# A change to a kernel

A Trainium2 kernel in raw Bass. Each change is traced through the code before it is run; then its result is given, and at the end why.

## The inputs

From the reference program:

~~~python
D_MODEL = 1024
BATCH = 1
SEQ = 256
DEPTH = 2
CHUNK = 64
PE_DIM = 256
EPS = 1e-6
M_HEADS = 4
M_DK = 256
M_DV = 256
M_QK = M_HEADS * M_DK
M_V = M_HEADS * M_DV
CONV_K = 4
R_HEADS = 4
R_DK = 256
R_DV = 512
R_QK = R_HEADS * R_DK
R_V = R_HEADS * R_DV
ROPE_BASE = 10000.0
D_FF = 4 * D_MODEL
IN_SIZES = (M_QK, M_QK, M_V, M_V, M_HEADS, M_HEADS, R_QK, R_QK, R_V, R_V, D_MODEL, D_MODEL)
N_IN = M_QK * 2 + M_V * 2 + M_HEADS * 2 + R_QK * 2 + R_V * 2 + D_MODEL * 2
F_GATE_OFFSET = M_QK * 2 + M_V * 2 + M_HEADS
GLA_HEADS = 4
GLA_VW = D_MODEL // 2
GLA_DV = GLA_VW // GLA_HEADS
GLA_KW = GLA_VW // 2
GLA_DK = GLA_KW // GLA_HEADS
GLA_LORA = 16
GLA_TAU = 16.0
GLA_CHUNK = 64
RWKV_W = D_MODEL - GLA_VW
RWKV_HEAD = 64
RWKV_HEADS = RWKV_W // RWKV_HEAD
RWKV_W_LORA = 32
RWKV_A_LORA = 32
RWKV_G_LORA = 96
RWKV_LNX_EPS = 64e-5
ATT_HEADS = 8
ATT_HEAD = D_MODEL // ATT_HEADS
IDX_HEADS = 8
IDX_DIM = 64
TOPK_MAX = 256
Q_BLOCK = 128
ROPE_THETA = 10000.0
NEG = -1e30
def setup_inputs(seed=0):
    out = dict(first_inputs(seed))
    for name, value in second_inputs(seed + 1).items():
        if name != "x":
            out[name + "_2"] = value
    return out
def setup_inputs(seed=0):
    import zlib
    import numpy as np
    out = dict(_drawn_inputs(seed))
    spreads = {}
    factors = {'conv_b': 5.812,
     'norm3_g': 3.933,
     'gla_a_b_2': 4.439,
     'gla_norm_g_2': 4.668,
     'rwkv_w2_2': 8.0,
     'rwkv_a0_2': 3.334,
     'rwkv_lnx_g_2': 2.856,
     'rwkv_lnx_b_2': 5.013}
    for name, (base, spread) in spreads.items():
        noise = np.random.default_rng([zlib.crc32(name.encode()), seed]).standard_normal(out[name].shape)
        drawn = base * np.exp(spread * noise) if base else spread * noise
        out[name] = __import__('jax').numpy.asarray(drawn.astype(out[name].dtype))
    for name, factor in factors.items():
        out[name] = (out[name] * factor).astype(out[name].dtype)
    return out
~~~

## The kernel

This version passes the check below. Parts that the changes do not touch are left out, as marked.

~~~python
from contextlib import ExitStack
import numpy as np
import concourse.bass as bass
from concourse import mybir
F32 = mybir.dt.float32
F32R = mybir.dt.float32r
U32 = mybir.dt.uint32
ALU = mybir.AluOpType
ACT = mybir.ActivationFunctionType
AXX = mybir.AxisListType.X
P = 128
D = 1024
S = 256
# ... lines 14 to 16 left out
CW = 512
# ... lines 18 to 29 left out
CHUNK, TILE = {}, {}
# ... lines 31 to 33 left out
        CHUNK[_name, _i] = _c
# ... lines 35 to 41 left out
for _name, _n, _ in ORDER_A:
# ... lines 43 to 61 left out
T_H, T_YM, T_YR, T_MG, T_H2, T_H3 = 0, 4, 8, 16, 20, 24
# ... lines 63 to 95 left out
GT = 4
# ... lines 97 to 103 left out
SETS = 16
SET_GROUPS = GROUPS // SETS
SET_T = SET_GROUPS * GT
GATE_BANKS = (6, 7, 1, 2, 3)
# ... lines 108 to 165 left out
HALVES = tuple(slice(t * P, (t + 1) * P) for t in range(TT))
# ... lines 167 to 186 left out
ODD_ACT = steps("it", "index0", "index1", "qt0", "qt1", "qt2", "qt3", "E00", "E01", "E10", "E11", "C00", "C01", "C10", "C11")
# ... lines 188 to 216 left out
        self.act_hi = sb("act_hi", [P, KD, S], F32R)
        self.act_lo = sb("act_lo", [P, KD, S], F32R)
        self.ident_sb = sb("ident_sb", [P, P])
        self.ident = self.ident_sb[:, :]
        self.psum = [ctx.enter_context(nc.psum_tensor(f"bank{b}", [P, CW], F32)) for b in range(8)]
# ... lines 222 to 227 left out
def first_block(nc, ctx, m, x_in, rows, cols, bgate, p_t, w_pe, final_row, identity, consts_a):
    raw, w_hi, w_lo, x, act_hi, act_lo, ident, psum = m.raw, m.w_hi, m.w_lo, m.x, m.act_hi, m.act_lo, m.ident, m.psum
# ... lines 230 to 245 left out
    mix_hi = sb("mix_hi", [P, 16, S], F32R, memory)
    mix_lo = sb("mix_lo", [P, 16, S], F32R, memory)
# ... lines 248 to 330 left out
    def wait_read(eng, c, layer):
        by_act, count = TAKEN[c]
        if by_act:
            eng.wait_ge(read_act, count + layer * A_LAYER["read_act"])
        else:
            eng.wait_ge(read_dve, count + layer * A_LAYER["read_dve"])
    with nc.Block() as block:
        @block.sync
        def _(sp):
# ... lines 340 to 347 left out
        def _(pool):
            pool.dma_start(ident, identity).then_inc(ident_loaded, 16)
# ... lines 350 to 376 left out
        def _(pe):
            def mm3(dst, lh, ll, rh, rl, first, last):
# ... lines 379 to 384 stand in the diff
                    pe.wait_ge(lo_ready, base + (k + 1))
                    apart = half is not None and j == per - 1
                    for kk, t in [(n, t) for t in range(TT) for n in range(KB)] if apart else [(n, t) for n in range(KB) for t in range(TT)]:
                        ki = j * KB + kk
                        if ready is not None and t == 0:
                            ready(j, kk)
                        ts = slice(t * P, (t + 1) * P)
                        ws = slice(kk * CW, (kk + 1) * CW)
                        last = mm3(psum[2 * (c % 2) + t][:, :], hi[:, ki, ts], lo[:, ki, ts], w_hi[:, k % SPLIT, ws],
                                   w_lo[:, k % SPLIT, ws], ki == 0, ki == per * KB - 1)
                        if apart and t == 0 and kk == KB - 1:
                            last.then_inc(half, 1)
                    last.then_inc(tile_used, 1)
            def featured(base, k0, c, hi, lo, ready):
                for j in range(2):
                    k = k0 + j
                    pe.wait_ge(lo_ready, base + (k + 1))
                    for kk, f in [(kk, f) for f in range(4) for kk in range(KB)] if ready is None else [(kk, f) for kk in range(KB) for f in range(4)]:
                        if ready is not None and f == 0:
                            ready(j, kk)
# ... lines 405 to 408 left out
                        nc.tensor.matmul(dst, wh, hi[:, ki, :], start=ki == 0 and f % 2 == 0, stop=False)
                        nc.tensor.matmul(dst, wh, lo[:, ki, :], start=False, stop=False)
                        last = nc.tensor.matmul(dst, wl, hi[:, ki, :], start=False, stop=ki == KD - 1 and f % 2 == 1)
                    last.then_inc(tile_used, 1)
            def transposes(src, blocks, first=0):
                for b in range(first // 2, (first + blocks) // 2):
                    for k in (2 * b, 2 * b + 1):
                        for t in range(TT):
                            last = nc.tensor.transpose(psum[4 + b][:, (k % 2) * S + t * P:(k % 2) * S + (t + 1) * P],
                                                       src(k, t), ident)
                    last.then_inc(trans_done, 1)
            pe.wait_ge(ident_loaded, 16)
            for layer in range(LAYERS):
                base = layer * TILES_A
# ... lines 423 to 434 stand in the diff
                        if kk % 2 == 0:
                            pe.wait_ge(t_lo, first + (j * KB + kk) // 2 + 1 + layer * A_LAYER["t_lo"])
                    return wait
                def normed(i):
                    for t in range(TT):
                        pe.wait_ge(xn_ready, TT * i + t + 1 + layer * A_LAYER["xn_ready"])
                        for k in range(KD):
                            last = nc.tensor.transpose(psum[4 + k // 2][:, (k % 2) * S + t * P:(k % 2) * S + (t + 1) * P],
                                                       gate[:, t, k * P:(k + 1) * P], ident)
# ... lines 444 to 446 left out
                def input_gates(j, kk):
                    by_bank(T_H)(j, kk)
# ... lines 449 to 451 left out
                    for t in range(TT):
                        for k in range(KD):
                            ts = slice(t * P, (t + 1) * P)
                            last = mm3(psum[6][:, t * 8:t * 8 + 8], act_hi[:, k, ts], act_lo[:, k, ts], gw_hi[:, k, :],
                                       gw_lo[:, k, :], k == 0, k == KD - 1)
                    last.then_inc(gate_mm, 1)
                feat("mqk", 0, act_hi, act_lo, input_gates)
                if layer == 0:
                    pe.wait_ge(const_loaded, 16)
                pe.wait_ge(lf_ready, 1 + layer * A_LAYER["lf_ready"])
                lf = gl[:, 2, :, :]
# ... lines 463 to 474 stand in the diff
                                               ident[0:HEADS, 0:HEADS])
                last.then_inc(gate_mm, 1)
                for h in range(HEADS):
                    sel = cst("headsel")[0:HEADS, h * P:(h + 1) * P]
                    last = nc.tensor.matmul(psum[4 + h // 2][:, (h % 2) * S:(h % 2 + 1) * S], sel, mrow[:, :], start=True, stop=True)
# ... lines 480 to 487 stand in the diff
                            pe.wait_ge(y_read, HEADS * layer + h)
                        if h == 0:
                            wait_read(pe, v_chunk, layer)
                        w = weighed[:, h % 2, :]
                        nc.tensor.matmul(psum[6][:, 0:width], w[:, 0:P], values(0, h), start=True, stop=True)
                        nc.tensor.matmul(psum[7][:, 0:width], w[:, P:2 * P], values(0, h), start=True, stop=False)
                        nc.tensor.matmul(psum[7][:, 0:width], w[:, 2 * P:3 * P], values(1, h), start=False, stop=True).then_inc(y_done, 1)
                    def scores(h):
                        if h >= 2:
                            pe.wait_ge(weighed_ready, h0 + h - 1 + layer * A_LAYER["weighed_ready"])
                        bank = psum[4 + h % 2]
                        for d in range(2):
                            nc.tensor.matmul(bank[:, 0:S], qk_t[:, 8 + 2 * h + d, 0:P], qk_t[:, 2 * h + d, :], start=d == 0, stop=d == 1)
                        for d in range(2):
                            last = nc.tensor.matmul(bank[:, S:S + P], qk_t[:, 8 + 2 * h + d, P:S], qk_t[:, 2 * h + d, P:S],
                                                    start=d == 0, stop=d == 1)
                        last.then_inc(score_done, 1)
                    pe.wait_ge(qk_ready, 4 * (layer + 1))
                    scores(0)
                    scores(1)
                    between(0, 0)
                    outputs(0)
                    scores(2)
                    between(0, 1)
                    outputs(1)
                    scores(3)
# ... lines 514 to 529 stand in the diff
                for i in range(4):
# ... lines 531 to 538 stand in the diff
                nat("gr", 1, act_hi, act_lo)
                pe.wait_ge(t_lo, T_YR + 4 + layer * A_LAYER["t_lo"])
                transposes(lambda k, t: y[:, t, D + k * P:D + (k + 1) * P], KD)
                nat("br", 0, mix_hi, mix_lo, by_bank(T_YR))
                nat("br", 1, mix_hi, mix_lo, tiles=(0, 1, 2))
                pe.wait_ge(merged_ready, 1 + layer * A_LAYER["merged_ready"])
                transposes(lambda k, t: merged[:, t, k * P:(k + 1) * P], KB)
                nat("br", 1, mix_hi, mix_lo, tiles=(3,))
                nat("out", 0, mix_hi, mix_lo, by_bank(T_MG), tiles=(0,))
                pe.wait_ge(merged_ready, 2 + layer * A_LAYER["merged_ready"])
# ... lines 549 to 554 stand in the diff
                        feat(one, i, act_hi, act_lo, by_bank(T_H2) if half == 0 and i == 0 else None)
                    def up_half(j, kk):
                        if kk == 0:
# ... lines 558 to 563 stand in the diff
                for i in range(2):
                    for t in range(TT):
                        for k in range(2):
                            last = nc.tensor.matmul(psum[4 + 2 * i + t][:, :], pt_sb[:, k, t * P:(t + 1) * P],
# ... lines 568 to 573 stand in the diff
                act.wait_ge(raw_loaded[k % RAW], base * (16 // RAW) + 16 * (k // RAW + 1))
                if free:
# ... lines 576 to 593 left out
            for layer in range(LAYERS):
                base = layer * TILES_A
                def stream(name, i, left=0):
                    for j in range(PER_CHUNK[name] - left):
                        split_hi(base, TILE[name, i] + j + SPLIT)
                def taken(name, i):
                    act.wait_ge(tile_used, base + (TILE[name, i] + PER_CHUNK[name]))
                def norm(i):
# ... lines 602 to 609 left out
                    for b in range(KD // 2):
                        act.wait_ge(trans_done, first + b + 1 + layer * A_LAYER["trans_done"])
                        for k in (2 * b, 2 * b + 1):
                            ins = nc.scalar.activation(act_hi[:, k, :], psum[4 + b][:, (k % 2) * S:(k % 2 + 1) * S], ACT.Copy,
# ... lines 614 to 660 left out
                def gates(name, i, func, dst, src=None):
                    stream(name, i)
                    wait_read(act, CHUNK[name, i], layer)
# ... lines 664 to 684 left out
                def held_gate(i):
                    wait_read(act, CHUNK["rg", i], layer)
                    held = gate[:, :, i * CW:(i + 1) * CW]
                    do(nc.scalar.activation(held, held, ACT.Silu), gated)
                first_tile = TILE["rg", 0]
# ... lines 690 to 715 left out
                for half, (one, two) in enumerate((("ffa1", "ffa2"), ("ffb1", "ffb2"))):
                    for i in range(4):
                        stream(one, i)
                        taken(one, i)
                        if 4 * half + i >= 1:
                            act.wait_ge(ff_lo, 4 * half + i + layer * A_LAYER["ff_lo"])
# ... lines 722 to 725 left out
                        act.wait_ge(sq_ready, 4 * half + i + 1 + layer * A_LAYER["sq_ready"])
# ... lines 727 to 742 left out
        def _(dve):
# ... lines 744 to 749 left out
            for layer in range(LAYERS):
                base = layer * TILES_A
                def stream(name, i, left=0):
                    for j in range(PER_CHUNK[name] - left):
                        split_lo(base, TILE[name, i] + j + SPLIT)
# ... lines 755 to 827 left out
                for h in range(HEADS):
                    m = psum[4 + h // 2][:, (h % 2) * S:(h % 2 + 1) * S]
                    for b, t, masked in ((0, 0, 1), (1, 1, 0), (2, 1, 1)):
                        dst, src = decayed[:, h, b, :], m[:, t * P:(t + 1) * P]
# ... lines 832 to 841 left out
                        do(V.tensor_tensor(val_m[:, t, 2 * i:2 * i + 2, 0:MDV], psum[2 * (CHUNK["mv", i] % 2) + t][:, :].rearrange("p (h n) -> p h n", h=2),
                                           r.rearrange("p (h n) -> p h n", h=2), ALU.add), read_dve if t else None)
                def weigh(h0, h, scale, weights_of):
                    dve.wait_ge(score_done, h0 + h + 1 + layer * A_LAYER["score_done"])
                    if h >= 2:
                        dve.wait_ge(y_done, h0 + h - 1 + layer * A_LAYER["y_done"])
# ... lines 848 to 886 left out
                first_tile = TILE["mo", 0]
# ... lines 888 to 917 left out
                        do(V.tensor_tensor(merged[:, t, cs], psum[2 * (CHUNK["bm", i] % 2) + t][:, :], gate[:, t, cs], ALU.mult), read_dve if t else None)
                def rotate(i):
                    wait_read(dve, CHUNK["rqk", i], layer)
# ... lines 921 to 943 left out
                first_tile = TILE["rg", 0]
# ... lines 945 to 999 left out
                for half, (one, two) in enumerate((("ffa1", "ffa2"), ("ffb1", "ffb2"))):
                    for i in range(4):
                        stream(one, i)
                        wait_read(dve, CHUNK[one, i], layer)
                        do(V.tensor_tensor(conv[:, :, :], conv[:, :, :], conv[:, :, :], ALU.mult), sq_ready)
                        dve.wait_ge(ff_hi, 4 * half + i + 1 + layer * A_LAYER["ff_hi"])
# ... lines 1006 to 1037 left out
def second_block(nc, ctx, m, base, erows, ecols, lora_w, side_w, keys, ln_rows, consts_b, spill, out):
    raw, w_hi, w_lo, x, act_hi, act_lo, ident, psum = m.raw, m.w_hi, m.w_lo, m.x, m.act_hi, m.act_lo, m.ident, m.psum
# ... lines 1040 to 1114 left out
    nat = {"a": nat_of(cw), "b": nat_of(pm), "k": nat_of(pinv), "v": nat_of(sgw)}
# ... lines 1116 to 1147 left out
    pq, keys_sb = pairs_of(40, 4), pairs_of(44, 4)
# ... lines 1149 to 1180 left out
    before = {}
# ... lines 1182 to 1185 left out
        before[_k] = holder.get(buffer[_k])
# ... lines 1187 to 1191 left out
    act_own, dve_own = sem("b_act_own"), sem("b_dve_own")
# ... lines 1193 to 1211 left out
    odd_pe, odd_act, odd_dve = sem("odd_pe"), sem("odd_act"), sem("odd_dve")
    att_hi, att_lo = sem("att_hi"), sem("att_lo")
    ln_var, ln_std = sem("ln_var"), sem("ln_std")
    s_done, s_read = sem("s_done"), sem("s_read")
# ... lines 1216 to 1218 left out
    sel_t, ijg_ready = sem("sel_t"), sem("ijg_ready")
# ... lines 1220 to 1232 left out
    def wait_read(eng, c):
        by, count = READ_B[c]
        eng.wait_ge(read_act if by == "act" else read_dve, count)
# ... lines 1236 to 1240 left out
    def _(sp):
        def stream(first, end, source):
            for k in range(first, end):
                wait_lo(sp, k - RAW)
                sp.dma_start(raw[:, k % RAW, :], m.weights[source + k - first]).then_inc(raw_loaded[k % RAW], 16)
        at = base + RAW
        for layer in range(LAYERS):
# ... lines 1248 to 1269 left out
    def _(pool):
# ... lines 1271 to 1279 left out
        def lo(k):
# ... lines 1281 to 1283 left out
        for k in MIX_LO_BY_POOL:
            lo(base + k)
# ... lines 1286 to 1288 left out
        def peer_layer(layer):
            first, g0 = base + PEER_UV[layer], GROUPS * layer
            def weigh(g):
                pool.wait_ge(hot_eq, g0 + g + 1)
                at = hot_j[:, g % HOT, :, :]
                nc.gpsimd.tensor_tensor(at, at, ijg[:, 2, g * GT:(g + 1) * GT].unsqueeze(2).broadcast_to([P, GT, KEYS]), ALU.mult).then_inc(hot_ready, 1)
            for q in range(FIRST_GATED):
                if q in LO_BY_POOL:
                    lo(first + q)
            for g in range(HOT):
                weigh(g)
            for p in range(FIRST_GATED, LAST_GATED + 1):
                if p + 1 in LO_BY_POOL:
                    lo(first + p + 1)
# ... lines 1303 to 1316 left out
    def _(pe):
        mm = nc.tensor.matmul
# ... lines 1319 to 1324 stand in the diff
                wait_read(pe, c - 2)
            for j in tiles:
                k = k0 + j
                wait_lo(pe, k)
                apart = half is not None and j == 1
                for kk_, t in [(n, t) for t in range(TT) for n in range(KB)] if apart else [(n, t) for n in range(KB) for t in range(TT)]:
# ... lines 1331 to 1335 left out
                    mm(dst, act_hi[:, ki, HALVES[t]], w_hi[:, k % SPLIT, ws], start=ki == 0, stop=False)
                    mm(dst, act_hi[:, ki, HALVES[t]], w_lo[:, k % SPLIT, ws], start=False, stop=False)
                    last = mm(dst, act_lo[:, ki, HALVES[t]], w_hi[:, k % SPLIT, ws], start=False, stop=ki == KD - 1)
                    if apart and t == 0 and ki == KD - 1:
                        last.then_inc(half, 1)
                last.then_inc(tile_used, 1)
        def featured(name, i, split=None):
# ... lines 1343 to 1345 left out
            for j in range(2):
                k = k0 + j
                wait_lo(pe, k)
                for f in range(4):
                    for kk_ in range(KB):
# ... lines 1351 to 1355 left out
                        wh, wl = w_hi[:, k % SPLIT, ws], w_lo[:, k % SPLIT, ws]
                        mm(dst, wh, act_hi[:, ki, :], start=ki == 0 and f % 2 == 0, stop=False)
# ... lines 1358 to 1366 stand in the diff
                                               src[:, t, k * P:(k + 1) * P], ident)
                    if t == TT - 1 and k % 2:
                        last.then_inc(tr_done, 1)
# ... lines 1370 to 1373 left out
        for g in range(2):
            for k in range(KD):
                dst, ws = psum[4][:, g * S:(g + 1) * S], slice(g * P, (g + 1) * P)
                mm(dst, side_hi[:, k, ws], act_hi[:, k, :], start=k == 0 and g == 0, stop=False)
                mm(dst, side_hi[:, k, ws], act_lo[:, k, :], start=False, stop=False)
                last = mm(dst, side_lo[:, k, ws], act_hi[:, k, :], start=False, stop=k == KD - 1 and g == 1)
# ... lines 1380 to 1398 left out
        for t in range(TT):
            last = mm(psum[6 + t][:, :], side_t[G2[0], 0, HALVES[t]], lora[G2[0], G2[1]], start=True, stop=True)
# ... lines 1401 to 1404 left out
        for e in range(2):
            for t in range(TT):
                for g in range(GP):
                    es = slice(e * GDK, (e + 1) * GDK)
                    last = mm(psum[4 + e][:, (t * GP + g) * P:(t * GP + g + 1) * P], kin[es, g, HALVES[t]], qin[es, g, HALVES[t]],
                              start=True, stop=True)
        last.then_inc(even_pe, 1)
        for t in range(TT):
            for g in range(GP):
                last = nc.tensor.transpose(psum[6][:, (t * GP + g) * P:(t * GP + g + 1) * P], en[:, g, HALVES[t]], ident)
# ... lines 1415 to 1417 left out
        def by_act(step, t):
            pe.wait_ge(rw_act, TT * RW_ACT[step] - TT + t + 1)
# ... lines 1420 to 1425 stand in the diff
            for f in range(FT):
                last = mm(psum[4 + t][:, 2 * f:2 * f + 2], sq[:, f, HALVES[t]], cst("half"), start=True, stop=True)
# ... lines 1428 to 1438 left out
        for t in range(TT):
            by_dve("norm", t)
# ... lines 1441 to 1446 stand in the diff
                for c in range(CH):
                    if t or c:
                        mm(psum[6 + t][:, g * S:(g + 1) * S], qz[:, c, g, HALVES[t]], state[:, t * CH + c, g, :],
# ... lines 1450 to 1456 left out
        for t in range(TT):
            by_dve("tilde", t)
            for n, src in enumerate((ar[:, :, 0, HALVES[t]], bt[:, :, HALVES[t]], kt[:, :, HALVES[t]], rkv[:, 2, :, HALVES[t]])):
                if t and n == 2:
                    pe.wait_ge(even_act, EVEN_ACT["copied"])
                for f in range(FT):
                    last = nc.tensor.transpose(psum[4 * t + n][:, f * P:(f + 1) * P], src[:, f, :], ident)
            last.then_inc(rw_pe, 1)
        for t in range(TT):
            by_act("nat", t)
            for n, src in enumerate((bt, kt)):
                for f in range(FT):
                    for c in range(CH):
                        at = slice(t * P + c * CHUNK_T, t * P + (c + 1) * CHUNK_T)
                        for e in range(2):
                            es = slice(e * RN, (e + 1) * RN)
                            last = mm(psum[4 * t + 2 * n + e][chunks[c], f * P:(f + 1) * P], src[es, f, at], ar[es, f, :, at], start=True, stop=True)
# ... lines 1474 to 1479 stand in the diff
                    for cs in chunks:
                        last = mm(psum[4 * t][cs, hs], lrb[cs, t, e, f, 0, :], dd[cs, t, e, f, :], start=True, stop=True)
# ... lines 1482 to 1493 left out
        for t in range(TT):
            by_dve(f"d{LEVELS - 1}", t)
            for f in range(FT):
                for e in range(2):
                    hs, es = slice((2 * f + e) * RN, (2 * f + e + 1) * RN), slice(e * RN, (e + 1) * RN)
                    for c, cs in enumerate(chunks):
                        mm(psum[4 * t][cs, hs], lrk[cs, t, e, f, 0, :], nat["v"][cs, t, hs], start=True, stop=True)
                        last = mm(psum[4 * t + 2 + c][es, f * CHUNK_T:(f + 1) * CHUNK_T], nat["a"][cs, t, hs], dt_[cs, t, e, f, :],
# ... lines 1502 to 1510 left out
        def outer(t, c):
            for f in range(FT):
                fs = slice(f * P, (f + 1) * P)
                mm(psum[4 * t + 2 + c][:, fs], nat["k"][chunks[c], t, fs], nat["v"][chunks[c], t, fs], start=f == 0, stop=False)
        def direct(t):
            for f, e, hs in head_of:
                for cs in chunks:
                    mm(psum[4 * t][cs, hs], lrk[cs, t, e, f, 1, :], nat["v"][cs, t, hs], start=f == 0 and e == 0, stop=False)
# ... lines 1519 to 1524 left out
        for n in range(CHUNKS):
# ... lines 1526 to 1528 left out
            if n:
# ... lines 1530 to 1533 left out
                if n < CHUNKS - 1:
                    mm(grown[:, :], ident, s_all[:, n - 1, :, :].rearrange("p f s -> p (f s)"), start=False, stop=False)
                for f in range(FT):
# ... lines 1537 to 1542 stand in the diff
                    fs = slice(f * P, (f + 1) * P)
                    last = mm(grown[:, fs], nat["b"][cs, t, fs], uu[cs, t, fs], start=False, stop=f == FT - 1)
                last.then_inc(chain_pe, 1)
            for f, e, hs in head_of:
                last = mm(psum[4 * t][cs, hs], lrb[cs, t, e, f, 1, :], uu[cs, t, hs], start=False, stop=f == FT - 1 and e == 1)
            if c == CH - 1:
                last.then_inc(rw_pe, 1)
# ... lines 1550 to 1561 stand in the diff
            wait_read(pe, CHUNK_B[f"pq{layer}", 1])
            for t in range(TT):
                for h in range(PH):
                    last = mm(psum[4 * (1 - t) + h // 2][:, (h % 2) * 2 * KEYS:(h % 2 + 1) * 2 * KEYS], pq[:, h, HALVES[t]], keys_sb[:, h, :],
                              start=True, stop=True)
                last.then_inc(s_done, 1)
# ... lines 1568 to 1573 stand in the diff
                dst = psum[GATE_BANKS[g % len(GATE_BANKS)]][:, :].rearrange("p (j t) -> p j t", t=GT)
                for i in range(GT):
                    last = mm(dst[:, :, i], hot_i[:, g % HOT, i, :], hot_j[:, g % HOT, i, :], start=True, stop=True)
                last.then_inc(gates_done, 1)
            def hidden(p):
# ... lines 1579 to 1586 left out
                for jj in range(2):
                    dst = psum[4 + p % 2][:, jj * S:(jj + 1) * S]
                    for kk_ in range(KD):
                        ws = slice((2 * kk_ + jj) * P, (2 * kk_ + jj + 1) * P)
                        mm(dst, wh[:, ws], act_hi[:, kk_, :], start=kk_ == 0 and jj == 0, stop=False)
                        mm(dst, wh[:, ws], act_lo[:, kk_, :], start=False, stop=False)
                        last = mm(dst, wl[:, ws], act_hi[:, kk_, :], start=False, stop=kk_ == KD - 1 and jj == 1)
# ... lines 1594 to 1615 left out
            for p in range(HELD):
                hidden(p)
                if p == SELECTED:
                    for t in range(TT):
                        pe.wait_ge(sel_ready, 2 * layer + t + 1)
# ... lines 1621 to 1628 stand in the diff
            for p in range(HELD, EXPERT_PAIRS):
                hidden(p)
# ... lines 1631 to 1640 stand in the diff
                last = nc.tensor.transpose(psum[4 + h // 2][:, (h % 2) * S + t * P:(h % 2) * S + (t + 1) * P],
                                           qin_[:, t, h * P:(h + 1) * P], ident)
        for n, src in enumerate((kn, kid)):
            for t in range(TT):
                last = nc.tensor.transpose(psum[6 + n][:, t * P:(t + 1) * P], src[:, t, :], ident)
        last.then_inc(odd_pe, 1)
        pe.wait_ge(odd_act, ODD_ACT["it"])
        pe.wait_ge(odd_dve, ODD_DVE["kib"])
        for t in range(TT):
            if t:
                natural("oq", 0, (1,))
                pe.wait_ge(odd_act, ODD_ACT["index0"])
            n = (t + 1) * P
            for h in range(IH // 2):
                last = mm(psum[4 + h][:, 0:2 * n].rearrange("p (c s) -> p c s", c=2), qi_t[:, h, HALVES[t]],
                          kib[:, :].rearrange("p (c s) -> p c s", c=2)[:, :, 0:n], start=True, stop=True)
            last.then_inc(odd_pe, 1)
        def turn(b):
            for h in (2 * b, 2 * b + 1):
                for t in range(TT):
                    last = nc.tensor.transpose(psum[b][:, (h % 2) * S + t * P:(h % 2) * S + (t + 1) * P], qn[:, t, h * AD:(h + 1) * AD], ident)
            last.then_inc(odd_pe, 1)
        def logits(t, hh):
            for h in range(4 * hh, 4 * hh + 4):
                dst = psum[h // 2][:, (h % 2) * S:(h % 2 + 1) * S] if t else psum[4 + hh][:, (h % 4) * P:(h % 4 + 1) * P]
                last = mm(dst, q_t[:, h, HALVES[t]], k_t[:, 0:(t + 1) * P], start=True, stop=True)
            last.then_inc(odd_pe, 1)
        def turn_weights(t, hh):
            pe.wait_ge(odd_dve, ODD_DVE[f"N{t}{hh}"])
            for h in range(4 * hh, 4 * hh + 4):
                for s in range(t + 1):
                    dst = psum[h // 2][:, ((h % 2) * TT + s) * P:((h % 2) * TT + s + 1) * P] if t else psum[6 + hh][:, (h % 4) * P:(h % 4 + 1) * P]
                    last = nc.tensor.transpose(dst, logit_at[t][:, h, HALVES[s]], ident)
            last.then_inc(odd_pe, 1)
        def attended(t, hh):
            pe.wait_ge(odd_act, ODD_ACT[f"C{t}{hh}"])
# ... lines 1677 to 1682 left out
            last.then_inc(odd_pe, 1)
        natural("oq", 1)
# ... lines 1685 to 1699 stand in the diff
        for t, hh in UNITS_BY_HEADS:
            attended(t, hh)
# ... lines 1702 to 1705 left out
        natural("oout", 1, half=half_done)
        peer_layer(1, 16)
    @block.scalar
    def _(act):
# ... lines 1710 to 1716 left out
        def stream(name, i, tiles=(0, 1)):
            for j in tiles:
                split_hi(base + TILE_B[name, i] + j + SPLIT)
        def taken(name, i):
            act.wait_ge(tile_used, base + TILE_B[name, i] + 2)
        def bank(name, i, t):
            return psum[2 * (CHUNK_B[name, i] % 2) + t]
        def split_t(first):
            for b in range(KD // 2):
                act.wait_ge(tr_done, first + b + 1)
                do(A.activation(act_hi[:, 2 * b:2 * b + 2, :].rearrange("p k s -> p (k s)"), psum[4 + b][:, :], ACT.Copy), tr_hi)
# ... lines 1728 to 1741 left out
        for t in range(2):
            do(A.activation(gqk[:, 2 * t:2 * t + 2, :].rearrange("p f s -> p (f s)"), bank("gqk", 0, t)[:, :], ACT.Copy),
# ... lines 1744 to 1781 left out
        for n, name in enumerate("rkv"):
# ... lines 1783 to 1792 left out
            if n == 1:
                act.wait_ge(even_dve, EVEN_DVE["decayed"])
                for t in range(TT):
                    by_dve("cumsum", t)
                    ts = HALVES[t]
# ... lines 1798 to 1811 left out
        for t in range(TT):
            by_pe("nat", t)
            for n, name in enumerate("abkv"):
                do(A.activation(nat[name][:, t, :], psum[4 * t + n][:, :], ACT.Copy), rw_act if n == 3 else None)
# ... lines 1816 to 1830 left out
        layer_norm(0)
        def peer_layer(layer, t0):
# ... lines 1833 to 1843 stand in the diff
                    do(A.activation(ss[t][:, 4 * b:4 * b + 4, :].rearrange("p f s -> p (f s)"), psum[4 * (1 - t) + b][:, :], ACT.Copy),
                       s_read if b == 3 else None)
            do(A.activation(psum[0][:, 0:KEYS], cst("iota"), ACT.Copy), iota_ready)
            tile, g0, p0, w0 = base + PEER_UV[layer], GROUPS * layer, EXPERT_PAIRS * layer, len(WEIGHED) * layer
            def gelu(p):
                act.wait_ge(tile_used, tile + hidden_at(p) + 1)
                src = psum[4 + p % 2][:, :].rearrange("p (j s) -> p j s", j=2)
                n = TOKENS_BEFORE[p]
                if n:
                    last = A.activation(src[:, :, 0:n], src[:, :, 0:n], ACT.Gelu)
                if n < S:
                    last = A.activation(pairs_of(p, 1)[:, :, n:S], src[:, :, n:S], ACT.Gelu)
                last.then_inc(gelu_ready, 1)
            def stage(g):
                act.wait_ge(applied, g0 + g + 1)
                src = psum[GATE_BANKS[g % len(GATE_BANKS)]][:, :].rearrange("p (j t) -> p j t", t=GT)
                j0, ts = 2 * PAIRS_BEFORE[g], slice(g * GT, (g + 1) * GT)
                A.activation(hid[:, j0:HELD_J, ts], src[:, j0:HELD_J, :], ACT.Copy)
# ... lines 1862 to 1864 left out
                A.activation(staged[:, s % 2, :, n * GT:(n + 1) * GT], src[:, HELD_J:KEYS, :], ACT.Copy).then_inc(gates_read, 1)
# ... lines 1866 to 1879 left out
            for q in range(2 * EXPERT_PAIRS):
                kind, n, _ = expert_at(q)
# ... lines 1882 to 1953 left out
    def _(dve):
# ... lines 1955 to 1961 left out
        def stream(name, i, tiles=(0, 1)):
            for j in tiles:
                split_lo(base + TILE_B[name, i] + j + SPLIT)
        def taken(name, i):
            dve.wait_ge(tile_used, base + TILE_B[name, i] + 2)
        def bank(name, i, t):
# ... lines 1968 to 1974 left out
        def residual(t, n, src, signal=None):
# ... lines 1976 to 2041 left out
            do(V.tensor_scalar(rkind[:, f, :], cst("half"), ecolumn("r_k", f), None, ALU.mult))
# ... lines 2043 to 2210 left out
        def peer_layer(layer, t0):
# ... lines 2212 to 2231 left out
            def choose(t):
                dve.wait_ge(s_read, 2 * layer + t + 1)
# ... lines 2234 to 2251 left out
                dve.wait_ge(s_read, 2 * layer + 2)
# ... lines 2253 to 2267 left out
            def apply(g):
                dve.wait_ge(gates_done, g0 + g + 1)
                dve.wait_ge(gelu_ready, p0 + PAIRS_BEFORE[g])
                src = psum[GATE_BANKS[g % len(GATE_BANKS)]][:, :].rearrange("p (j t) -> p j t", t=GT)
                at = hid[:, 0:2 * PAIRS_BEFORE[g], g * GT:(g + 1) * GT]
                V.tensor_tensor(at, src[:, 0:2 * PAIRS_BEFORE[g], :], at, ALU.mult).then_inc(applied, 1)
                if g + HOT < GROUPS:
                    one_hot(g + HOT)
            def weigh(p):
                dve.wait_ge(gelu_ready, p0 + p + 1)
                if p < HELD:
                    n = TOKENS_BEFORE[p]
                    at, src = pairs_of(p, 1)[:, :, 0:n], psum[4 + p % 2][:, :].rearrange("p (j s) -> p j s", j=2)[:, :, 0:n]
                else:
# ... lines 2282 to 2284 left out
                    at, src = late[:, :, n:n + 2, :], psum[4 + p % 2][:, :].rearrange("p (j s t) -> p s j t", j=2, s=SETS)
                V.tensor_tensor(at, src, at, ALU.mult).then_inc(weighed, 1)
            def lower(o):
                dve.wait_ge(c_hi_ready, p0 + o + 1)
                if o < HELD:
                    halves = lambda ap: ap.rearrange("p (j s) -> p j s", j=2)
                    src = pairs_of(o, 1)
                else:
                    halves = lambda ap: ap.rearrange("p (j s t) -> p s j t", j=2, s=SETS)
                    n = 2 * (o - HELD)
                    src = late[:, :, n:n + 2, :]
                V.tensor_tensor(halves(c_lo[:, o % 2, :]), src, halves(c_hi[:, o % 2, :]).bitcast(F32), ALU.subtract).then_inc(c_lo_ready, 1)
# ... lines 2297 to 2305 left out
            dve.wait_ge(ijg_ready, 2 * layer + 2)
            for g in range(HOT):
                one_hot(g)
            for q in range(FIRST_GATED - 1, 2 * EXPERT_PAIRS):
                kind, n, _ = expert_at(q)
# ... lines 2311 to 2332 left out
        def rope(dst, src, width, t, signal=None):
# ... lines 2334 to 2353 left out
        def index_score(t):
            n = (t + 1) * P
            dve.wait_ge(odd_act, ODD_ACT[f"index{t}"])
# ... lines 2357 to 2392 left out
        def weights(t, hh):
            n, hs = (t + 1) * P, slice(4 * hh, 4 * hh + 4)
            dve.wait_ge(odd_act, ODD_ACT[f"E{t}{hh}"])
# ... lines 2396 to 2404 left out
        for t in range(TT):
            src = bank("okv", 0, t)
# ... lines 2407 to 2409 left out
        for t in range(TT):
            src = bank("okv", 0, t)
# ... lines 2412 to 2494 left out
        both = {"mqk": ("mq", "mk"), "rqk": ("rq", "rk")}
# ... lines 2496 to 2499 left out
        for name, _, _ in ORDER_A:
# ... lines 2501 to 2541 left out
def _expert_tiles(u, v):
    u = u.reshape(KEYS, KEYS // 2, 2, KD, P).transpose(1, 4, 3, 2, 0).reshape(KEYS // 2, P, TW)
    v = v.reshape(KEYS, KEYS // 2, 2 * D).transpose(1, 0, 2)
    tiles = []
# ... lines 2546 to 2548 left out
def _second_block_arrays(i):
# ... lines 2550 to 2553 left out
    mr, mk, mv, mwl, mal, mgl = np.split(mu, (ends[5:-1] - ends[4]))
# ... lines 2555 to 2568 left out
    for layer in range(LAYERS):
# ... lines 2570 to 2599 left out
~~~

## The check

Each version is built for the chip and then run in the instruction-level simulator with its race detector on. The run must end, and the outputs must be finite and agree with the reference within bounds. A version can fail by a data race, a semaphore race, a deadlock, NaN or inf, wrong values, a read of memory that it has not written, or a refusal by the build. The simulator fills memory that was never written with NaN and refuses most reads of bytes that still belong to an earlier tile.

## Change 1, to the kernel above

~~~diff
--- before.py
+++ after.py
@@ -379,6 +379,10 @@
                 nc.tensor.matmul(dst, lh, rh, start=first, stop=False)
                 nc.tensor.matmul(dst, lh, rl, start=False, stop=False)
                 return nc.tensor.matmul(dst, ll, rh, start=False, stop=last)
+            wide_ident = ident.unsqueeze(1).broadcast_to([P, CW // P, P])
+            def warm(bank, n):
+                for _ in range(n):
+                    nc.tensor.matmul(psum[bank][:, :], ident, wide_ident, start=True, stop=True)
             def natural(base, k0, c, per, hi, lo, ready, tiles, half):
                 for j in range(per) if tiles is None else tiles:
                     k = k0 + j
@@ -423,12 +427,14 @@
                 def bank_free(c):
                     if c >= 2:
                         wait_read(pe, c - 2, layer)
-                def nat(name, i, hi, lo, ready=None, tiles=None, half=None):
+                def nat(name, i, hi, lo, ready=None, tiles=None, half=None, warmth=0):
                     if tiles is None or 0 in tiles:
                         bank_free(CHUNK[name, i])
+                        warm(2 * (CHUNK[name, i] % 2), warmth)
                     natural(base, TILE[name, i], CHUNK[name, i], PER_CHUNK[name], hi, lo, ready, tiles, half)
-                def feat(name, i, hi, lo, ready=None):
+                def feat(name, i, hi, lo, ready=None, warmth=0):
                     bank_free(CHUNK[name, i])
+                    warm(2 * (CHUNK[name, i] % 2), warmth)
                     featured(base, TILE[name, i], CHUNK[name, i], hi, lo, ready)
                 def by_bank(first):
                     def wait(j, kk):
@@ -463,12 +469,13 @@
                 nc.tensor.matmul(psum[7][:, 0:HEADS], cst("cum"), lf[:, 0, :], start=True, stop=True)
                 nc.tensor.matmul(psum[7][:, HEADS:2 * HEADS], cst("ones"), lf[:, 0, :], start=True, stop=False)
                 nc.tensor.matmul(psum[7][:, HEADS:2 * HEADS], cst("cum"), lf[:, 1, :], start=False, stop=True).then_inc(gate_mm, 1)
-                feat("mqk", 1, act_hi, act_lo)
+                feat("mqk", 1, act_hi, act_lo, warmth=3)
                 pe.wait_ge(gi_ready, 1 + layer * A_LAYER["gi_ready"])
                 for t in range(TT):
                     last = nc.tensor.transpose(psum[6][0:HEADS, t * P:(t + 1) * P], gi[:, t, :], ident)
                 last.then_inc(gate_mm, 1)
                 feat("mqk", 2, act_hi, act_lo)
+                warm(4, 5)
                 pe.wait_ge(m_ready, 1 + layer * A_LAYER["m_ready"])
                 for t in range(TT):
                     last = nc.tensor.transpose(psum[7][:, 8 + t * HEADS:8 + (t + 1) * HEADS], mrow[:, t * P:(t + 1) * P],
@@ -480,8 +487,8 @@
                 last.then_inc(gate_mm, 1)
                 feat("mqk", 3, act_hi, act_lo)
                 nat("mv", 0, act_hi, act_lo)
-                nat("mv", 1, act_hi, act_lo)
-                def attend(h0, width, values, qk_ready, v_chunk, y_read, between):
+                nat("mv", 1, act_hi, act_lo, warmth=7)
+                def attend(h0, width, values, qk_ready, v_chunk, y_read, between, warmth=0):
                     def outputs(h):
                         pe.wait_ge(weighed_ready, h0 + h + 1 + layer * A_LAYER["weighed_ready"])
                         if h >= 1:
@@ -514,16 +521,17 @@
                     between(1, 0)
                     outputs(2)
                     between(1, 1)
+                    warm(4, warmth)
                     outputs(3)
                 pe.wait_ge(mmask_ready, HEADS + layer * A_LAYER["mmask_ready"])
                 attend(0, MDV + 1, lambda t, h: val_m[:, t, h, :], mqk_ready, CHUNK["mv", 1], my_read,
-                       lambda i, j: nat("mo", i, act_hi, act_lo, tiles=(j,)))
+                       lambda i, j: nat("mo", i, act_hi, act_lo, tiles=(j,)), warmth=2)
                 nat("gm", 0, act_hi, act_lo)
-                nat("gm", 1, act_hi, act_lo, tiles=(0,))
+                nat("gm", 1, act_hi, act_lo, tiles=(0,), warmth=3)
                 pe.wait_ge(y_ready, 2 + layer * A_LAYER["y_ready"])
                 transposes(lambda k, t: y[:, t, k * P:(k + 1) * P], KD)
                 nat("gm", 1, act_hi, act_lo, tiles=(1,))
-                nat("bm", 0, mix_hi, mix_lo, by_bank(T_YM))
+                nat("bm", 0, mix_hi, mix_lo, by_bank(T_YM), warmth=1)
                 nat("bm", 1, mix_hi, mix_lo)
                 for i in range(4):
                     feat("rqk", i, act_hi, act_lo)
@@ -531,8 +539,8 @@
                     nat("rv", i, act_hi, act_lo)
                 attend(HEADS, RDV, lambda t, h: val_r[:, t, h * RDV:(h + 1) * RDV], rqk_ready, CHUNK["rv", 3], ry_read,
                        lambda i, j: nat("rg", i, act_hi, act_lo, tiles=(j,)))
-                for i in range(2, 4):
-                    nat("rg", i, act_hi, act_lo)
+                nat("rg", 2, act_hi, act_lo)
+                nat("rg", 3, act_hi, act_lo, warmth=3)
                 nat("gr", 0, act_hi, act_lo)
                 pe.wait_ge(y_ready, 6 + layer * A_LAYER["y_ready"])
                 transposes(lambda k, t: y[:, t, k * P:(k + 1) * P], KD)
@@ -549,6 +557,7 @@
                 transposes(lambda k, t: merged[:, t, k * P:(k + 1) * P], KB, KB)
                 nat("out", 0, mix_hi, mix_lo, by_bank(T_MG), tiles=(1,))
                 nat("out", 1, mix_hi, mix_lo, half=half_done)
+                warm(4, 1)
                 normed(1)
                 for half, (one, two) in enumerate((("ffa1", "ffa2"), ("ffb1", "ffb2"))):
                     for i in range(4):
@@ -558,6 +567,7 @@
                             pe.wait_ge(ff_lo, 4 * half + j + 1 + layer * A_LAYER["ff_lo"])
                     for i in range(2):
                         nat(two, i, mix_hi, mix_lo, up_half, half=half_done if half and i else None)
+                warm(4, 2)
                 normed(2)
                 nat("peg", 0, act_hi, act_lo, by_bank(T_H3))
                 pe.wait_ge(pe_loaded, layer * 32 + 32)
@@ -568,6 +578,8 @@
                                                     wpe_sb[:, k, i * CW:(i + 1) * CW], start=k == 0, stop=k == 1)
                 last.then_inc(pe_mm, 1)
                 nat("peg", 1, act_hi, act_lo, half=half_done)
+                wait_read(pe, CHUNK["peg", 0], layer)
+                warm(2 * (CHUNK["peg", 0] % 2), 9 if layer else 6)
         @block.scalar
         def _(act):
             def split_hi(base, k, free=True):
@@ -1319,6 +1331,10 @@
         def halves_of(ki, split):
             if split is not None and ki % 2 == 0:
                 pe.wait_ge(tr_lo, split + ki // 2 + 1)
+        wide_ident = ident.unsqueeze(1).broadcast_to([P, CW // P, P])
+        def warm(bank, n):
+            for _ in range(n):
+                mm(psum[bank][:, :], ident, wide_ident, start=True, stop=True)
         def natural(name, i, tiles=(0, 1), split=None, half=None):
             c, k0 = CHUNK_B[name, i], base + TILE_B[name, i]
             if c >= 2:
@@ -1358,9 +1374,11 @@
                         mm(dst, wh, act_lo[:, ki, :], start=False, stop=False)
                         last = mm(dst, wl, act_hi[:, ki, :], start=False, stop=ki == KD - 1 and f % 2 == 1)
                 last.then_inc(tile_used, 1)
-        def transposes(src, ready=None):
+        def transposes(src, ready=None, warmth=(0, 0)):
             for t in range(TT):
                 if ready is not None:
+                    for _ in range(warmth[t]):
+                        mm(psum[4][:, :].rearrange("p (k s) -> p k s", k=2)[:, :, HALVES[t]], ident, wide_ident[:, 0:2, :], start=True, stop=True)
                     pe.wait_ge(x_ready, normed(ready, t))
                 for k in range(KD):
                     last = nc.tensor.transpose(psum[4 + k // 2][:, (k % 2) * S + t * P:(k % 2) * S + (t + 1) * P],
@@ -1420,6 +1438,7 @@
         def by_dve(step, t):
             pe.wait_ge(rw_dve, TT * RW_DVE[step] - TT + t + 1)
         for t in range(TT):
+            warm(4 + t, 1)
             by_dve("bonus", t)
             for f in range(FT):
                 mm(psum[7][:, t * RH + 2 * f:t * RH + 2 * f + 2], kt[:, f, HALVES[t]], rkind[:, f, :], start=True, stop=True)
@@ -1441,6 +1460,7 @@
             for f in range(FT):
                 last = nc.tensor.transpose(psum[4 + t][:, f * P:(f + 1) * P], norm[:, t, f * P:(f + 1) * P], ident)
             last.then_inc(rw_pe, 1)
+        warm(6, 4)
         pe.wait_ge(even_dve, EVEN_DVE["states"])
         for t in range(TT):
             for g in range(GP):
@@ -1474,6 +1494,8 @@
             last.then_inc(rw_pe, 1)
         for n in range(LEVELS):
             for t in range(TT):
+                if t == 0 and n == 1:
+                    warm(1, 4)
                 by_dve(f"d{n - 1}" if n else "lr", t)
                 for e, f in heads:
                     hs = slice((e * FT + f) * CHUNK_T, (e * FT + f + 1) * CHUNK_T)
@@ -1537,6 +1559,7 @@
                     last = mm(psum[4 * t][cs, f * P:(f + 1) * P], ar[:, f, 1, at], s_all[:, n - 1, f, :], start=False, stop=False)
             else:
                 direct(0)
+                warm(4, 8)
             pe.wait_ge(chain_dve, 2 * n + 1)
             if n < CHUNKS - 1:
                 for f in range(FT):
@@ -1550,12 +1573,13 @@
             if n == 1:
                 outer(1, 0)
                 direct(1)
+        warm(1, 7)
         pe.wait_ge(rw_out, TT)
         transposes(ymix)
         natural("eout", 0, split=4)
         natural("eout", 1, half=half_done)
         def peer_layer(layer, split):
-            transposes(x, 2 * layer)
+            transposes(x, 2 * layer, (6, 5) if layer else (6, 6))
             featured(f"pq{layer}", 0, split=split)
             featured(f"pq{layer}", 1)
             pe.wait_ge(keys_loaded, 16 * (layer + 1))
@@ -1568,6 +1592,9 @@
             pe.wait_ge(s_read, 2 * layer + 1)
             tile, g0, p0, w0 = base + PEER_UV[layer], GROUPS * layer, EXPERT_PAIRS * layer, len(WEIGHED) * layer
             def gates(g):
+                if g == 0:
+                    pe.wait_ge(s_read, 2 * layer + 2)
+                    pe.wait_ge(ijg_ready, 2 * layer + 2)
                 pe.wait_ge(hot_ready, g0 + g + 1)
                 if g >= len(GATE_BANKS):
                     pe.wait_ge(gates_read, g0 + g + 1 - len(GATE_BANKS))
@@ -1621,8 +1648,6 @@
                         for n in range(3):
                             last = nc.tensor.transpose(psum[6 + t][:, n * P:(n + 1) * P], sel[:, t, n, :], ident)
                         last.then_inc(sel_t, 1)
-                    pe.wait_ge(ijg_ready, 2 * layer + 2)
-                    pe.wait_ge(s_read, 2 * layer + 2)
             pe.wait_ge(gates_read, g0 + GROUPS)
             for o in range(EARLY):
                 output(o)
@@ -1631,10 +1656,11 @@
             for o in range(EARLY, EXPERT_PAIRS):
                 output(o)
         peer_layer(0, 8)
-        transposes(x, 1)
+        transposes(x, 1, (9, 7))
         natural("oqi", 0, split=12)
         natural("okv", 0)
         natural("oq", 0, (0,))
+        warm(4, 1)
         pe.wait_ge(odd_dve, ODD_DVE["turned"])
         for h in range(IH // 2):
             for t in range(TT):
@@ -1685,15 +1711,18 @@
         wait_read(pe, CHUNK_B["oq", 0])
         turn(0)
         turn(1)
+        warm(6, 2)
         pe.wait_ge(odd_act, ODD_ACT["qt1"])
         logits(0, 0)
         logits(1, 0)
+        warm(6, 2)
         pe.wait_ge(odd_dve, ODD_DVE["rope"])
         turn(2)
         turn(3)
         pe.wait_ge(odd_act, ODD_ACT["qt3"])
         logits(0, 1)
         logits(1, 1)
+        warm(6, 11)
         for t in range(TT):
             for hh in range(2):
                 turn_weights(t, hh)
@@ -1833,11 +1862,12 @@
             split_t(t0)
             split_hi(base + PEER_Q[layer] + 1)
             for i in range(2):
-                stream(f"pq{layer}", i)
+                stream(f"pq{layer}", i, (0,))
                 taken(f"pq{layer}", i)
                 for t in range(2):
                     do(A.activation(pq[:, 4 * i + 2 * t:4 * i + 2 * t + 2, :].rearrange("p f s -> p (f s)"), bank(f"pq{layer}", i, t)[:, :], ACT.Copy),
                        read_act if t else None)
+                stream(f"pq{layer}", i, (1,))
             for t in range(TT):
                 act.wait_ge(s_done, 2 * layer + t + 1)
                 for b in range(4):
~~~

### Trace

1. Inventory, in diff order.
 - First block, PE: `wide_ident` [128,4,128] and `warm(bank, n)`, which writes a whole bank.
 - `nat` and `feat` gain `warmth`, run after `bank_free`.
 - mqk 1 (3); `warm(4,5)` before `m_ready`; mv 1 (7); `attend` `warm(4, warmth)` before `outputs(3)`.
 - gm 1 (3), bm 0 (1), rg 3 (3); bank 4 before `normed(1)` and `normed(2)`; peg 0's bank at the end of a layer, behind a new `wait_read`.
 - Second block, PE: `warm`; `transposes` writes half-columns of bank 4 before `x_ready`; banks 4 and 5 before bonus, 6 before states, 1 at level 1, 4 in the chain, 1 before `rw_out`.
 - `gates(0)` takes over the waits on `s_read` and `ijg_ready`. Bank 4 before `turned`; bank 6 three times in attention.
 - ACT: the second pq split moves behind the PSUM copy.

2. Operand legality. The stationary operand is `ident` [128,128] fp32, and the moving one has 4*128 = 512 columns with a zero step in the middle. The output is 512 fp32 = 2048 bytes, one bank. A 2-D output with a 3-D moving operand already stands in `ar[es, f, :, at]`. The half form has [128,2,128] on both sides. `ident` is loaded before use: `pe.wait_ge(ident_loaded, 16)` precedes the layer loop. The operands are legal.

3. Can a warm matmul destroy an open accumulation? The Trainium skill's PSUM page says a start clears the bits of a whole bank, so each site must have no unfinished group. `nat` and `feat` warm before ki = 0, and only when tile 0 is in `tiles`, so gm 1's second tile is not restarted. The first real matmul there has start set. That holds.

4. Banks reached through `bank_free`. For mv 1, bm 0, gm 1 and rg 3 the wait is `wait_read(pe, c - 2, layer)`, for the chunk that used the same pair of banks, so the writes are covered. If mqk 1 is chunk 1, no wait is taken. In layer 0 nothing has used bank 2. In layer 1 the last reader is the peg gate's Sigmoid, and PE has already waited `xn_ready` of the new layer, made from the x to which that gated product was added. The order is transitive.

5. `warm(4,5)`: bank 4 held the transposes of `normed(0)`. `input_gates` calls `by_bank(T_H)`, which waits `t_lo` 1, 2, 3, 4 for banks 4 to 7, after the lo subtraction. The printed gate work uses banks 6 and 7. The next printed write to bank 4 is headsel after `m_ready`. The bank is idle.

6. `attend`: scores 0 and 2 go to bank 4, 1 and 3 to bank 5. Is score 2 still being read at the warm? `outputs(2)` waited `weighed_ready` h0+3, which is weigh(2). Score 3 is untouched in bank 5. Closed by that wait.

7. Before `normed(1)`: merged transposes used 4,5 then 6,7. The out 0 tile 0 waits `t_lo` for the first two banks, tile 1 for the rest. Before `normed(2)`: `by_bank(T_H2)` did it in ffa1 0. For peg, `wait_read(pe, CHUNK["peg", 0], layer)` precedes the write. Its reader needs peg 0 and `pe_mm`, both issued before this wait, so no cycle shows. The half-signalled peg 1 banks are the other pair.

8. `transposes(x, …)`: at t = 0 the warm covers columns 0:128 and 256:384. At t = 1 it covers 128:256 and 384:512. The t = 0 transposes of k = 0, 1 lie in the first set and survive; readers start only at `tr_done`, after t = 1. Previous use of bank 4 for layer 0 is ymix, whose lo is waited by eout's `split=4`. After peer layer 0 the last even `hidden` is in bank 4; outputs of those pairs consume c_lo, made after gelu or weigh read the bank. The wait inside `output` is not printed. Before peer layer 1, the banks of `attended` are left out too.

9. Moved waits. Scores for t = 1 go to banks 0 to 3, for t = 0 to banks 4 to 7, and `s_read` 2*layer+1 stays before `hidden`. Hidden writes only banks 4 and 5. Gate banks are 6, 7, 1, 2, 3; `gates(0)` now waits for both values, and later groups follow it in PE order. `sel_t` is incremented in the SELECTED step, so `gates(0)` must follow that step. FIRST_GATED and SELECTED are not printed, but the old code needed that order as well, since its waits protected gates.

10. ACT pq. Taking SPLIT as 2 from the `split_hi(base + PEER_Q[layer] + 1)` line, tiles Q and Q+1 are split before i = 0. The stream gives Q+2; `taken` needs only Q and Q+1; then Q+3 follows. At i = 1, Q+4 comes first, and `taken` needs Q+2 and Q+3, both done. DVE waiting for Q+3's hi waits for a copy that needs only earlier tiles. There is no cycle.

11. Bonus: `warm(4 + t, 1)` stands before `by_dve("bonus", t)`. Banks 4 and 5 held the `kin` by `qin` scores. Has their reader finished? The next printed PE work is the transposes into bank 6, then lines 1415 to 1417, left out. No printed wait proves it. This remains a possible race.

12. `warm(6,4)` before states: bank 6 held the en transposes; lines 1428 to 1438 are left out. Unproved. Level 1, bank 1: it held the b products of t = 0; level 0 waited `by_dve("lr", 0)`, which made lrb from them. The printed level matmuls use only `psum[4 * t]`. Chain `warm(4,8)` at n = 0: bank 4 held t = 1's lrk products; the waits in front of the chain are left out. `warm(1,7)`: printed chain outputs are 4t and 4t+2+c, so bank 1 is not among them.

13. Attention. `warm(4,1)` before turned: oqi with `split=12` waited for the readers of bank 4. The first `warm(6,2)` is tighter: index scores of t = 1 filled banks 4 to 7 and ACT reads them at `index1`. PE's wait for qt1, which implies index1, stands after this warm. Between are `natural("oq", 1)` and `wait_read(pe, CHUNK_B["oq", 0])`. If the reader of oq 0 comes after index1 on its queue the order is transitive; those lines are left out. The later bank 6 warms follow qt1 and precede `turn_weights`' use of `psum[6+hh]`, so they are idle.

14. Weighing. Every printed conflict closes, and the new waits show care about bank ownership. The riskiest new access is `warm(6, 2)` after `turn(1)`, closed only if `wait_read` of oq 0 implies index1; next are bonus and the chain's bank 4. If one fails, a data race on a PSUM bank would be met first. No fault is proved by the printed lines, so the forecast is a pass with that reservation.

Verdict before the run: it passes the check (chance of passing: 66 in 100).

### Result

The version failed with a data race.

~~~text
PsumBankConflict: PSUM bank conflict (core 0): PE WRITE(bank6) and the earlier Activation READ(bank6) both use PSUM bank 6, partitions 0-31, and nothing orders them: the earlier instruction is Activation instruction #1142 and engine PE is only synchronized with Activation instructions through #1139.
Prior Instruction I-26854 : ACT Activation wait:S[b_act_own]>=58 out=[dt.float32@rel_set+3072:[[4096, 128], [1, 512]]] in=[dt.float32@bank6_set:[[512, 128], [1, 512]], 0, 1, 0] func=ActivationFunctionType.Relu  update:S[b_act_own]++1
Current Instruction I-19926 :  PE Matmult out=[dt.float32@bank6_set:[[512, 128], [1, 512]]] in=[dt.float32@ident_sb_set:[[128, 128], [0, 4], [1, 128]], dt.float32@ident_sb_set:[[128, 128], [1, 128]]] start_tensor_calc=True stop_tensor_calc=True tile_size=(128, 128) tile_position=(0, 0) 
~~~

## Trying a fix

Step 13's open case: PE's bank 6 write is `warm(6, 2)` after `turn(1)`, Activation #1142 is a full-width Relu, matching t = 1 index scores. Synchronization through #1139 shows that `wait_read` of oq 0 falls short. Waiting `index1` there frees bank 6; later bank 6 warms follow `qt1`.

~~~diff
--- before.py
+++ after.py
@@ -1712,4 +1712,5 @@
         turn(0)
         turn(1)
+        pe.wait_ge(odd_act, ODD_ACT["index1"])
         warm(6, 2)
         pe.wait_ge(odd_act, ODD_ACT["qt1"])
~~~

The `index1` count comes after Activation's reads of the t = 1 index scores, so bank 6 is free at the warm. Those scores and both turns are already issued, and `qt1` is a later count of the same semaphore, so the wait adds no cycle. The main risk is a fault hidden behind this one: bank 4 before peer layer 1, where the readers of `attended` are left out. A pass is likely. Chance of passing: 86 in 100.

The patched version passed the check.

The run confirms the added wait as a cure: the race is gone and none was hidden behind it, including before peer layer 1. The patched version was not run on a chip. That the `index1` count follows the bank 6 read rests on left-out ACT lines. Moving the first `warm(6, 2)` below the `qt1` wait should also do, since `qt1` is a later count than `index1`, but it gives up the place before that wait and was not run.

## Why change 1 failed

A filler write needs the same order after a bank's last reader as a real product. The index products of t = 1 go to `psum[4 + h]`. Before the change `turn(0)` and `turn(1)` wrote only banks 0 and 1, and `qt1` came before the next write to banks 4 to 7.

On a chip an overlap gives the PSUM page's `PSUM_COLLISION` and wrong data; a write landing first would overwrite the scores. That is not run.

The trace in hindsight. Step 13 reached the place and the missing order: "PE's wait for qt1, which implies index1, stands after this warm." It then let the site pass on the condition that the reader of oq 0 comes after index1 on its queue, which no printed line shows. Step 14 said "Every printed conflict closes", although steps 11 to 13 left several sites open.

`"index1"` precedes `"qt0"` in the `ODD_ACT` list, and the first printed `odd_act` wait that PE takes after the t = 1 products is `qt1`, below the new write. A read of the oq 0 projection banks says nothing by itself about bank 6.

The bonus, states and chain sites doubted in steps 11 and 12 stand unchanged in the patched version, so they are no races for this checker. Step 13's remark on the later bank 6 warms holds, since they follow `qt1`.

To carry over. When filler matmuls are put in front of an existing wait, name the last reader of the bank they write and find a wait already taken that covers that read, on the reader's own step or on anything ordered after it; a wait standing just below the filler does not protect it.
